# A change to a kernel

A Trainium2 kernel in Tile. Each change is traced through the code before it is run; then its result is given, and at the end why.

## The reference

~~~python
import math
import jax, jax.numpy as jnp
from jax import lax
import numpy as np
D_MODEL = 1024
BATCH = 1
SEQ = 2048
DEPTH = 1
HEAD_DIM = 64
N_Q_HEADS = 8
N_KV_HEADS = 2
GQ = N_Q_HEADS // N_KV_HEADS
WINDOW = 128
BLOCK = 128
ROPE_THETA = 10000.0
D_A = N_Q_HEADS * HEAD_DIM
D_KV = N_KV_HEADS * HEAD_DIM
CHUNK = 128
N_GROUPS = 4
D_B = D_MODEL // 2
GROUP_W = D_B // N_GROUPS
EPS = 1e-6
NEG = -1e30
SPLIT_SIZES = [D_A, D_KV, D_KV, D_A,
               D_B, D_B, D_B,
               2 * D_MODEL]
SPLIT_IDX = [int(s) for s in np.cumsum(SPLIT_SIZES)[:-1]]
D_IN = int(sum(SPLIT_SIZES))
kernel_name = "hybrid_swa_sink_gmlp_gated_block"
def _rms(x, g):
    xf = x.astype(jnp.float32)
    y = xf * lax.rsqrt(jnp.mean(xf * xf, axis=-1, keepdims=True) + EPS)
    return (y * g.astype(jnp.float32)).astype(x.dtype)
def _layernorm(x, g, b):
    xf = x.astype(jnp.float32)
    mu = jnp.mean(xf, axis=-1, keepdims=True)
    var = jnp.mean(jnp.square(xf - mu), axis=-1, keepdims=True)
    y = (xf - mu) * lax.rsqrt(var + EPS)
    return (y * g.astype(jnp.float32) + b.astype(jnp.float32)).astype(x.dtype)
def _rope(t, positions):
    half = HEAD_DIM // 2
    inv_freq = ROPE_THETA ** (-jnp.arange(half, dtype=jnp.float32) / half)
    ang = positions.astype(jnp.float32)[..., None] * inv_freq
    cos = jnp.cos(ang)[:, :, None, :]
    sin = jnp.sin(ang)[:, :, None, :]
    tf = t.astype(jnp.float32)
    t1, t2 = tf[..., :half], tf[..., half:]
    out = jnp.concatenate([t1 * cos - t2 * sin, t2 * cos + t1 * sin], axis=-1)
    return out.astype(t.dtype)
def _band(t):
    b, s, h, d = t.shape
    tb = t.reshape(b, s // BLOCK, BLOCK, h, d)
    prev = jnp.pad(tb[:, :-1], ((0, 0), (1, 0), (0, 0), (0, 0), (0, 0)))
    return jnp.concatenate([prev, tb], axis=2)
def _swa_with_sinks(q, k, v, sinks):
    b, s = q.shape[:2]
    nb = s // BLOCK
    qb = q.reshape(b, nb, BLOCK, N_KV_HEADS, GQ, HEAD_DIM)
    kb, vb = _band(k), _band(v)
    scores = jnp.einsum('bnqkgd,bnjkd->bnkgqj', qb, kb).astype(jnp.float32)
    scores = scores * (1.0 / math.sqrt(HEAD_DIM))
    qi = jnp.arange(BLOCK)[:, None]
    kj = jnp.arange(2 * BLOCK)[None, :]
    rel = qi + BLOCK - kj
    in_win = (rel >= 0) & (rel < WINDOW)
    blk = jnp.arange(nb)[:, None, None]
    valid = in_win[None] & ((blk > 0) | (kj[None] >= BLOCK))
    scores = jnp.where(valid[None, :, None, None], scores, NEG)
    sink = sinks.astype(jnp.float32).reshape(N_KV_HEADS, GQ)[None, None, :, :, None, None]
    sink = jnp.broadcast_to(sink, scores.shape[:-1] + (1,))
    probs = jax.nn.softmax(jnp.concatenate([scores, sink], axis=-1), axis=-1)[..., :-1]
    out = jnp.einsum('bnkgqj,bnjkd->bnqkgd', probs.astype(v.dtype), vb)
    return out.reshape(b, s, N_Q_HEADS * HEAD_DIM)
def _chunked_spatial_gating(u, v, ln_g, ln_b, w_s, b_s):
    b, s, _ = v.shape
    nc = s // CHUNK
    vn = _layernorm(v, ln_g, ln_b).reshape(b, nc, CHUNK, N_GROUPS, GROUP_W)
    causal = jnp.tril(jnp.ones((CHUNK, CHUNK), dtype=bool))
    w = jnp.where(causal[None], w_s, jnp.zeros((), w_s.dtype))
    sv = jnp.einsum('gts,bnsgc->bntgc', w, vn) + b_s.T[None, None, :, :, None]
    return u * sv.reshape(b, s, D_B)
def setup_inputs(seed: int = 0) -> dict:
    key = jax.random.key(seed)
    ks = jax.random.split(key, 18)
    f32 = jnp.float32
    nrm = lambda k, shape, s: jax.random.normal(k, shape, f32) * s
    x = jax.random.normal(ks[0], (BATCH, SEQ, D_MODEL), f32)
    c = jax.random.normal(ks[1], (BATCH, D_MODEL), f32)
    positions = jnp.broadcast_to(jnp.arange(SEQ, dtype=jnp.int32), (BATCH, SEQ))
    return {
        "x": x,
        "c": c,
        "positions": positions,
        "w_ada": nrm(ks[2], (DEPTH, D_MODEL, 3 * D_MODEL), 0.5 * D_MODEL ** -0.5),
        "b_ada": nrm(ks[3], (DEPTH, 3 * D_MODEL), 0.02),
        "g_pre": 1.0 + nrm(ks[4], (DEPTH, D_MODEL), 0.05),
        "g_post": 1.0 + nrm(ks[5], (DEPTH, D_MODEL), 0.05),
        "w_in": nrm(ks[6], (DEPTH, D_MODEL, D_IN), D_MODEL ** -0.5),
        "sinks": nrm(ks[7], (DEPTH, N_Q_HEADS), 1.0),
        "ln_v_g": 1.0 + nrm(ks[8], (DEPTH, D_B), 0.05),
        "ln_v_b": nrm(ks[9], (DEPTH, D_B), 0.02),
        "w_s": nrm(ks[10], (DEPTH, N_GROUPS, CHUNK, CHUNK), CHUNK ** -0.5),
        "b_s": 1.0 + nrm(ks[11], (DEPTH, N_GROUPS, CHUNK), 0.1),
        "w_proj_a": nrm(ks[12], (DEPTH, D_A, D_MODEL), D_A ** -0.5),
        "w_proj_b": nrm(ks[13], (DEPTH, D_B, D_MODEL), D_B ** -0.5),
        "w_out": nrm(ks[14], (DEPTH, D_MODEL, D_MODEL), D_MODEL ** -0.5),
    }
def reference(x, c, positions, w_ada, b_ada, g_pre, g_post, w_in, sinks,
              ln_v_g, ln_v_b, w_s, b_s, w_proj_a, w_proj_b, w_out):
    b, s, _ = x.shape
    c_act = jax.nn.silu(c)
    for l in range(DEPTH):
        ada = (c_act @ w_ada[l] + b_ada[l])[:, None, :]
        shift, scale, gate = jnp.split(ada, 3, axis=-1)
        h = _rms(x, g_pre[l]) * (1.0 + scale) + shift
        proj = h @ w_in[l]
        q, k, v, z_a, u_b, v_b, z_b, g_logits = jnp.split(proj, SPLIT_IDX, axis=-1)
        q = _rope(q.reshape(b, s, N_Q_HEADS, HEAD_DIM), positions)
        k = _rope(k.reshape(b, s, N_KV_HEADS, HEAD_DIM), positions)
        v = v.reshape(b, s, N_KV_HEADS, HEAD_DIM)
        y_a = _swa_with_sinks(q, k, v, sinks[l]) * jax.nn.silu(z_a)
        y_b = _chunked_spatial_gating(jax.nn.gelu(u_b, approximate=False),
                                      jax.nn.gelu(v_b, approximate=False),
                                      ln_v_g[l], ln_v_b[l], w_s[l], b_s[l])
        y_b = y_b * jax.nn.silu(z_b)
        gates = jax.nn.sigmoid(g_logits)
        gate_a, gate_b = jnp.split(gates, 2, axis=-1)
        merged = gate_a * (y_a @ w_proj_a[l]) + gate_b * (y_b @ w_proj_b[l])
        y = merged @ w_out[l]
        x = x + gate * _rms(y, g_post[l])
    return x
_drawn_inputs = setup_inputs
def setup_inputs(seed=0):
    import zlib
    import numpy as np
    out = dict(_drawn_inputs(seed))
    spreads = {}
    factors = {'g_post': 3.502, 'sinks': 37.504, 'ln_v_g': 8.0, 'ln_v_b': 35.317, 'b_s': 2.746}
    for name, (base, spread) in spreads.items():
        noise = np.random.default_rng([zlib.crc32(name.encode()), seed]).standard_normal(out[name].shape)
        drawn = base * np.exp(spread * noise) if base else spread * noise
        out[name] = __import__('jax').numpy.asarray(drawn.astype(out[name].dtype))
    for name, factor in factors.items():
        out[name] = (out[name] * factor).astype(out[name].dtype)
    return out
~~~

## The kernel

This version passes the check below. Parts that the changes do not touch are left out, as marked.

~~~python
import math
from contextlib import ExitStack
import concourse.bass as bass
import concourse.tile as tile
from concourse import mybir
from concourse._compat import with_exitstack
F32 = mybir.dt.float32
F32R = mybir.dt.float32r
I32 = mybir.dt.int32
AF = mybir.ActivationFunctionType
ALU = mybir.AluOpType
AX = mybir.AxisListType
P = 128
D = 1024
KT = D // P
# ... lines 16 to 20 left out
NB = SEQ // P
NEG = -1e30
EPS = 1e-6
SM = 0.125
MAGIC = 12582912.0
NPAIR = 19
LA = 3
C_C, C_BSH, C_BSC, C_GPRE, C_LNG, C_LNB, C_INV, C_SGN = 0, 8, 16, 24, 32, 36, 40, 41
NCOL = 42
def _pieces(v, bits):
    hi = round(v * 2.0**bits) / 2.0**bits
    return hi, v - hi
TWO_PI = 2.0 * math.pi
D1 = math.remainder(2.0**22, TWO_PI)
D0 = math.remainder(2.0**12, TWO_PI)
D1A, D1B = _pieces(D1, 11)
D0A, D0B = _pieces(D0, 11)
P1, P2 = _pieces(TWO_PI, 11)
BANK = ("X", "W", "Y", "X", "Y", "Z", "Y")
FRESH = (True, True, False, False, False, False, False)
NFIRST = 3
NLAST = 2
@with_exitstack
def hybrid_block(ctx: ExitStack, tc: tile.TileContext, xt, x, wada, wgate, wI, wP, wO,
                 colc, rowc, bs, sinks, ws, pos, consts, mcp, out):
    nc = tc.nc
    act, dve, pool, pe, sp = nc.scalar, nc.vector, nc.gpsimd, nc.tensor, nc.sync
    cp = ctx.enter_context(tc.tile_pool(name="cp", bufs=1))
    wp = ctx.enter_context(tc.tile_pool(name="wp", bufs=1))
    sb = ctx.enter_context(tc.tile_pool(name="sb", bufs=1))
    mp = ctx.enter_context(tc.tile_pool(name="mp", bufs=3))
    pX = ctx.enter_context(tc.tile_pool(name="pX", bufs=1, space=bass.MemoryType.PSUM))
    pb = ctx.enter_context(tc.tile_pool(name="pb", bufs=2, space=bass.MemoryType.PSUM))
    pS = ctx.enter_context(tc.tile_pool(name="pS", bufs=1, space=bass.MemoryType.PSUM))
    uid = [0]
# ... lines 56 to 62 stand in the diff
        t = wp.tile([P, 2 * 512], F32R, tag="W", name=nm("W"), bufs=BUFS["W"])
        return t.rearrange("p (a b) -> p a b", a=2)
    def T_new(dt=F32R):
        return sb.tile([P, 8 * 512], dt, tag="T", name=nm("T"), bufs=BUFS["T"])
    def flat(tag, dt=F32):
        return t2(tag, [P, 512], dt)
    def const(shape, name, dt=F32):
        return cp.tile(shape, dt, tag=name, name=name)
    def small(n, tag):
        return mp.tile([P, n], F32, tag=tag, name=nm(tag))
    def bank():
        return pb.tile([P, 512], F32, tag="b", name=nm("b"))
    def dram(name, shape):
        return tc.dram_tile(shape, F32, name=name)
    sS = [[dram(f"sS{n}_{i}", [P, 512]) for i in range(4)] for n in range(NPAIR)]
    hT = [[dram(f"hT{p}_{kt}", [P, 512]) for kt in range(4)] for p in range(7)]
    oT = {p: [dram(f"oT{p}_{kt}", [P, 512]) for kt in range(4)] for p in (1, 2, 4, 6)}
    g_s = [[dram(f"g{f}_{i}", [P, TG]) for i in range(4)] for f in range(16)]
    za_s = [dram(f"za{i}", [P, 4, TG]) for i in range(4)]
    ya_s = [dram(f"ya{i}", [P, 4, TG]) for i in range(4)]
    yb_s = [dram(f"yb{i}", [P, 4, TG]) for i in range(4)]
    m_s = [dram(f"m{i}", [P, KT, TG]) for i in range(4)]
    vb_s = [dram(f"vb{i}", [P, 4, TG]) for i in range(4)]
    vn_s = [dram(f"vn{s}", [P, 8, 512]) for s in range(NS)]
    q_s = [dram(f"q{s}", [P, 2, 4, NT]) for s in range(NS)]
    k_s = dram("k_s", [P, 2, P + SEQ])
    v_s = dram("v_s", [P, NB + 1, P])
    cs_s = [dram(f"cs{i}", [P, TG]) for i in range(2)]
    rs_s = dram("rs_s", [1, NT])
    col = const([P, 48], "col")[:, 0:NCOL]
    sp.dma_start(col, colc)
    ones = const([P, P], "ones")
    dve.memset(ones, 1.0)
    wide = ones[:, None, :].broadcast_to([P, 4, P])
    nhalf = const([P, 16], "nhalf")[:, 0:8]
# ... lines 98 to 100 left out
    ident, mC = cst[:, 0:P], cst[:, P : 2 * P]
    mcpt = const([P, P], "mcpt", I32)
    snk8 = const([P, 16], "snk8")[:, 0:8]
    AS = const([P, 2 * KT], "AS")
    A, SH = AS[:, 0:KT], AS[:, KT : 2 * KT]
    wT = const([P, 4, P], "wT")
    Tt = const([P, 4, P], "Tt")
    BK = {b: pX.tile([P, 512], F32, tag=b, name=f"bank{b}") for b in "XYZW"}
    def pow_rstd(dst, src, scale, eps=EPS):
        n = src.shape[1]
        v = small(n, "pw")
        pool.tensor_scalar(out=v, in0=src, scalar1=scale, scalar2=eps, op0=ALU.mult, op1=ALU.add)
        pool.tensor_tensor(out=dst, in0=v, in1=nhalf[:, :n], op=ALU.pow)
    def sub(o, a, b):
        dve.tensor_tensor(out=o, in0=a, in1=b, op=ALU.subtract)
    def psub(o, a, b, op=ALU.subtract):
        pool.tensor_tensor(out=o, in0=a, in1=b, op=op)
    def add(o, a, b):
        dve.tensor_tensor(out=o, in0=a, in1=b, op=ALU.add)
    def split(src, hi, lo):
        act.copy(hi, src)
        sub(lo, src, hi.bitcast(F32))
    def mm3(o, w, t, kts, start, stop):
        last = kts[-1]
        for kt in kts:
            sl = slice(kt * P, (kt + 1) * P)
            for n, (i, j) in enumerate(((0, 0), (0, 1), (1, 0))):
                pe.matmul(o, w[:, i, sl], t[:, j, kt, :], start=start and kt == kts[0] and n == 0,
                          stop=stop and kt == last and n == 2, skip_group_check=True)
# ... lines 130 to 139 left out
    def want(n):
        while cur["prep"] < min(n + 1, len(preps)):
            k = cur["prep"]
            fetch_to(k + 4)
            low_now()
            ready.append(w_of(preps[k]()))
            while cur["sum"] < min(k + 2, len(sums)):
                for f in sums[cur["sum"]]:
                    f()
                cur["sum"] += 1
            fetch_to(k + 5)
            cur["prep"] += 1
    def w_get():
        n = taken[0]
        taken[0] += 1
        want(n + LA)
        if n + LA >= len(preps):
            low_now()
        w = ready[n]
        ready[n] = None
        return w
    def w_of(src):
        w = w_new()
        act.copy(w[:, 0, :], src)
        due.append(lambda: sub(w[:, 1, :], src, w[:, 0, :].bitcast(F32)))
        return w
    hooks, slot = {}, [0]
    def later(n, f, post=False):
        hooks.setdefault((slot[0] + n, post), []).append(f)
    def do_hooks(post):
        for f in hooks.pop((slot[0], post), ()):
            f()
    def step(body):
        do_hooks(False)
        body()
        do_hooks(True)
        slot[0] += 1
    def fetch(env, key, src, tag="raw"):
        def f():
            r = flat(tag) if tag != "P" else t2("P", [P, 528])[:, 0:512]
            sp.dma_start(r if len(src.shape) == 2 else r.rearrange("p (a b) -> p a b", a=src.shape[1]), src)
            env[key] = r
        return f
    def combos(env, n, first):
# ... lines 184 to 196 stand in the diff
        def s4():
            low_now()
            second(env["A12"], env["A12"], env["A11"])
            keep(3, env["A12"])
        sums.extend([[], [s13, s2], [], [], [s4], [], []] if first else [[s13], [], [s2], [], [s4], [], []])
        preps.extend([lambda k=k: env[k] for k in ("A11", "S1", "A11", "A12", "A21", "A12", "A22")])
    def stream_fresh(quads, n=None):
        env, at = {}, len(preps)
        first = n is not None and n < NFIRST
        plan = [(0, "A11", "raw"), (1, "A21", "raw"), (1, "A22", ("P", "P", "S")[n] if first else "raw"),
                (3, "A12", "S" if first else "raw")]
        if first:
            plan.append((6, "A22", "raw"))
        for off, key, tag in plan:
            loads.append((at + off, fetch(env, key, quads[key], tag)))
        combos(env, n, first)
    def stream_stored(quads, n):
        env, at = {}, len(preps)
        srcs = (quads["A11"], sS[n][0], sS[n][1], quads["A12"], sS[n][2], sS[n][3], quads["A22"])
        for off, src in enumerate(srcs):
            loads.append((at + off, fetch(env, off, src)))
            preps.append(lambda off=off: env[off])
            sums.append([])
    def wI_quads(n):
        return {k: wI[n, i] for i, k in enumerate(("A11", "A12", "A21", "A22"))}
    def m_quads(s, i):
        a, b = m_s[2 * s], m_s[2 * s + 1]
        ts = slice(i * P, (i + 1) * P)
        return {"A11": a[:, 0:4, ts], "A12": a[:, 4:8, ts], "A21": b[:, 0:4, ts], "A22": b[:, 4:8, ts]}
    def by_product(m):
        lo = len(preps) - 7 * m
        for z in (preps, sums):
            z[lo:] = [z[lo + 7 * i + p] for p in range(7) for i in range(m)]
        mine = [(lo + ((k - lo) % 7) * m + (k - lo) // 7, f) for k, f in loads if k >= lo]
        loads[:] = [z for z in loads if z[0] < lo] + sorted(mine, key=lambda z: z[0])
    def presum(n):
        env, q = {}, wI_quads(n)
        for key in ("A11", "A21", "A22", "A12"):
            fetch(env, key, q[key], "x")()
        def s13():
            env["S1"] = flat("S")
            psub(env["S1"], env["A21"], env["A22"], ALU.add)
            psub(env["A21"], env["A11"], env["A21"])
            store(2, sS[n][0], env["S1"])
            store(2, sS[n][2], env["A21"])
        def s2():
            psub(env["A11"], env["S1"], env["A11"])
            store(2, sS[n][1], env["A11"])
        def s4():
            psub(env["A12"], env["A12"], env["A11"])
            store(2, sS[n][3], env["A12"])
# ... lines 248 to 250 left out
    for n in range(NPAIR - NLAST):
        stream_fresh(wI_quads(n), n)
        if n == NFIRST - 1:
            by_product(NFIRST)
# ... lines 255 to 260 left out
    for s in range(NS):
        for j in range(KT):
            for ab in range(2):
                env, at = {}, len(preps)
                loads.append((at, fetch(env, 0, wP[j, ab])))
                preps.append(lambda env=env: env[0])
# ... lines 267 to 272 left out
    def t_load(T, p, n, srcs):
        rs = []
        for src in srcs:
            rs.append(flat("x"))
            sp.dma_start(rs[-1], src)
        def high(k0):
            if k0 == 0:
                T[p] = t_new()
            for kt in (k0, k0 + 1):
                act.copy(T[p][:, 0, kt, :], rs[kt])
        def low(k0):
            for kt in (k0, k0 + 1):
                sub(T[p][:, 1, kt, :], rs[kt], T[p][:, 0, kt, :].bitcast(F32))
# ... lines 286 to 288 left out
    class Block:
        def __init__(self, banks, evac, tag="e"):
            self.b, self.evac, self.tag = banks, evac, tag
        def run(self, p, w, T):
            b = self.b
            mm3(b[BANK[p]], w, T[p], range(2), FRESH[p], False)
            do_hooks("mid")
            mm3(b[BANK[p]], w, T[p], range(2, 4), False, True)
            if p == 0:
                if b["W"] is not b["Y"]:
                    self.copy("Y", "X")
            elif p == 1:
                self.wsb = flat(self.tag)
                act.copy(self.wsb, b["W"])
                if b["W"] is b["Y"]:
                    self.copy("Y", "X")
            elif p == 2:
                if b["Z"] is not b["X"]:
                    self.copy("Z", "Y")
            elif p == 3:
                self.evac("11", b["X"], True)
                if b["Z"] is b["X"]:
                    self.copy("Z", "Y")
            elif p == 4:
                c = flat("e")
                add(c, b["Y"], self.wsb)
                self.evac("22", c, False)
            elif p == 5:
                add(self.wsb, b["Z"], self.wsb)
# ... lines 318 to 320 left out
        def copy(self, to, of):
            act.copy(self.b[to], self.b[of])
    def two_banks(x, y):
        return {"X": x, "Z": x, "Y": y, "W": y}
    ET = mybir.EngineType
    ctx.enter_context(tc.manual_schedule(engines={ET.PE, ET.Pool, ET.Activation, ET.DVE, ET.SP}))
    th = small(KT, "ss")
    cact = const([P, 16], "cact")[:, 0:KT]
    act.activation(out=th, in_=col[:, C_C : C_C + KT], func=AF.Tanh, scale=0.5)
    dve.scalar_tensor_tensor(out=cact, in0=th, scalar=1.0, in1=col[:, C_C : C_C + KT], op0=ALU.add, op1=ALU.mult)
    dve.tensor_scalar(out=cact, in0=cact, scalar1=0.5, scalar2=None, op0=ALU.mult)
    def warm(n):
        for _ in range(n):
            pe.matmul(BK["X"], ones, wide, start=True, stop=True, skip_group_check=True)
# ... lines 335 to 337 left out
    xh = [[None, None] for _ in range(KT)]
    for kt in range(4):
        xh[kt][1] = flat("q") if kt < 3 else ropew[:, 6, :]
        xh[kt][0] = (rg[:, 0:512], rg[:, 512:1024], wT.rearrange("p a b -> p (a b)"), Tt.rearrange("p a b -> p (a b)"))[kt]
    for kt in range(4):
        xh[4 + kt][1] = flat("x")
    for kt in range(4):
        xh[4 + kt][0] = flat("x")
    def x_load(h):
        for kt in range(KT):
            sp.dma_start(xh[kt][h], xt[0, kt][:, h * 512 : (h + 1) * 512])
    def ada_load(hf):
        for kk in range(KT):
            sp.dma_start(adaw[hf][kk // 4][:, kk % 4, :], wada[hf, kk])
    posi = ropew[:, 7, :].bitcast(I32)
    for g in range(NG):
        pool.dma_start(posi[32 * g : 32 * (g + 1), :], pos[g : g + 1, :].broadcast_to([32, TG]))
# ... lines 355 to 358 left out
    def rope_steps():
        a, n1, r, n0, s = (ropew[:, i, :] for i in range(5))
        def tsc(o, i, s1, op0, s2=None, op1=None):
            if op1 is None:
                dve.tensor_scalar(out=o, in0=i, scalar1=s1, scalar2=None, op0=op0)
            else:
                dve.tensor_scalar(out=o, in0=i, scalar1=s1, scalar2=s2, op0=op0, op1=op1)
        def stt(o, i, sc, i1):
            dve.scalar_tensor_tensor(out=o, in0=i, scalar=sc, in1=i1, op0=ALU.mult, op1=ALU.add)
        dve.tensor_copy(a, posi)
        yield
        tsc(a, a, col[:, C_INV : C_INV + 1], ALU.mult)
        yield
        tsc(n1, a, 2.0**-22, ALU.mult, MAGIC, ALU.add)
        yield
        tsc(n1, n1, -MAGIC, ALU.add)
# ... lines 375 to 377 left out
        tsc(n0, r, 2.0**-12, ALU.mult, MAGIC, ALU.add)
        yield
        tsc(n0, n0, -MAGIC, ALU.add)
# ... lines 381 to 383 left out
        tsc(a, r, MAGIC * 2.0**-11, ALU.add)
        yield
        tsc(a, a, -MAGIC * 2.0**-11, ALU.add)
# ... lines 387 to 397 left out
        dve.tensor_tensor(out=a, in0=s, in1=r, op=ALU.add)
        yield
        tsc(a, a, 1.0 / TWO_PI, ALU.mult, MAGIC, ALU.add)
        yield
        tsc(a, a, -MAGIC, ALU.add)
# ... lines 403 to 407 left out
        dve.tensor_tensor(out=r, in0=s, in1=r, op=ALU.add)
# ... lines 409 to 417 left out
        tsc(a, a, -1.0, ALU.mult, math.pi / 2, ALU.add)
        yield
        act.activation(out=a, in_=a, func=AF.Sin)
        sp.dma_start(cs_s[0], a)
    rope_it = rope_steps()
    def rope_do(n):
        for _ in range(n):
            next(rope_it, None)
    sq, rbs, rs0 = [None, None], [None, None], [None, None]
    def squares(h, kts):
        for kt in kts:
            if kt == 0:
                sq[h] = flat("e")
                act.activation(out=sq[h], in_=xh[kt][h], func=AF.Square)
            else:
                t = flat("m")
                act.activation(out=t, in_=xh[kt][h], func=AF.Square)
                add(sq[h], sq[h], t)
    def rstd(h, b):
        for i in range(4):
            pe.matmul(b[:, 2 * i : 2 * i + 2], sq[h][:, i * P : (i + 1) * P], ones[:, 0:2],
                      start=True, stop=True, skip_group_check=True)
        ss = small(4, "ss")
        dve.tensor_copy(ss, b[:, 0:8].rearrange("p (t two) -> p t two", two=2)[:, :, 0])
        rs0[h] = small(4, "rs")
        pow_rstd(rs0[h], ss, 1.0 / D)
    def rstd_out(h, b):
        for i in range(4):
            pe.matmul(b[:, i * P : (i + 1) * P], rs0[h][:, i : i + 1].broadcast_to([P, P]), ident,
                      start=True, stop=True, skip_group_check=True)
        rbs[h] = flat("e")
        act.copy(rbs[h], b)
    def xn(kt, h):
        dve.tensor_tensor(out=xh[kt][h], in0=xh[kt][h], in1=rbs[h], op=ALU.mult)
# ... lines 452 to 481 stand in the diff
        c1 = slice(kt, kt + 1)
        act.activation(out=xh[kt][h], in_=xh[kt][h], func=AF.Identity, scale=A[:, c1], bias=SH[:, c1])
    T = [None] * 7
    def t_src(p, kt):
        return (xh[kt][0], xh[kt][0], xh[kt][0], xh[kt + 4][0], xh[kt][1], xh[kt + 4][1], xh[kt + 4][0])[p]
    def t_y(p, kt):
        if p < 4:
            h_raw(kt + 4 * (p > 1), (0, 1, 1, 0)[p])
    def t_d(p, kt):
        if p in (1, 2, 4, 6):
            a = (None, xh[kt][1], xh[kt + 4][1], None, xh[kt + 4][1], None, xh[kt + 4][0])[p]
            b = xh[kt][1] if p == 4 else xh[kt][0]
            sub(t_src(p, kt), a, b)
    def t_hi(p, kt):
        if kt == 0 and T[p] is None:
            T[p] = t_new()
        act.copy(T[p][:, 0, kt, :], t_src(p, kt))
    def t_lo(p, kt):
        sub(T[p][:, 1, kt, :], t_src(p, kt), T[p][:, 0, kt, :].bitcast(F32))
    def t_part(p, i):
        if i < 4:
            t_y(p, i)
        if 1 <= i < 5:
            t_d(p, i - 1)
            t_hi(p, i - 1)
# ... lines 507 to 536 stand in the diff
            g = 2 * s + h
            for i, key in enumerate("cs"):
                t = flat("m")
                for r in range(4):
                    at = 64 * (r // 2) + r % 2
                    sp.dma_start(t[at : at + 64 : 2, :] if at < 64 else t[at:P:2, :], cs_s[i][32 * g : 32 * (g + 1), :])
                if key == "s":
                    later(3, lambda t=t: act.activation(out=t, in_=t, func=AF.Copy, scale=col[:, C_SGN : C_SGN + 1]))
                ropet[key, h] = t
    def setup_sgu():
        sp.dma_start(wT, ws)
        sp.dma_start(Tt.rearrange("p g t -> p (g t)"), bs.broadcast_to([P, 512]))
        def mask():
            pool.affine_select(out=wT, in_=wT, pattern=[[0, 4], [1, P]], compare_op=ALU.is_ge, fill=0.0,
                               base=0, channel_multiplier=-1)
        def go():
            rw = bank()
            pe.matmul(rw, ones, wT.rearrange("p g t -> p (g t)"), start=True, stop=True)
            later(1, lambda: fin(rw))
        def fin(rw):
            for g in range(4):
                dve.scalar_tensor_tensor(out=Tt[:, g, :], in0=rw[:, g * P : (g + 1) * P],
                                         scalar=col[:, C_LNB + g : C_LNB + g + 1], in1=Tt[:, g, :],
                                         op0=ALU.mult, op1=ALU.add)
        later(3, mask)
        later(5, go, True)
    def zero_heads():
        z = flat("S")
        pool.memset(z, 0.0)
        sp.dma_start(k_s[:, :, 0:P], z[:, 0 : 2 * P].rearrange("p (a b) -> p a b", a=2))
        sp.dma_start(v_s[:, 0, :], z[:, 0:P])
    def half(key):
        return int(key[1]) - 1
    def ft(key):
        return int(key[0]) - 1
    def store(n, dst, t):
        later(n, lambda: sp.dma_start(dst, t))
    def ev_vb(s, c0):
        def ev(key, src, psum):
            t = flat("e") if psum else src
# ... lines 577 to 579 left out
    def ln_step(s, i):
# ... lines 581 to 583 left out
        def turn():
            st["b"] = bank()
            for c in range(4):
                pe.transpose(st["b"][:, c * P : (c + 1) * P], t[:, c, :], ident)
# ... lines 588 to 593 left out
        def norm():
            mv, rv = st["mv"]
            vn = flat("q")
# ... lines 597 to 601 left out
    def rope_finish(h, R, put_out, wait):
        st = {}
        def turn():
            st["hi"] = flat("x", F32R)
# ... lines 606 to 608 left out
        def mix():
            psub(st["rot"], st["rot"], ropet["s", h], ALU.mult)
            dve.tensor_tensor(out=R, in0=R, in1=ropet["c", h], op=ALU.mult)
        def both():
            add(R, R, st["rot"])
            act.copy(st["hi"], R)
        def low():
            sub(R, R, st["rot"])
# ... lines 617 to 621 left out
    def rope_in(src, psum, tag):
        if not psum:
            return src
        R = flat(tag)
        act.copy(R, src)
        return R
    def ev_kv(s):
        def ev(key, src, psum):
# ... lines 630 to 636 left out
            else:
                t = src
                if psum:
                    t = flat("e")
                    act.copy(t, src)
                def turn():
                    b = bank()
                    for c in range(4):
                        pe.transpose(b[:, c * P : (c + 1) * P], t[:, c * P : (c + 1) * P], ident)
                    def out_():
                        o = flat("qS"[s])
                        act.copy(o, b)
# ... lines 649 to 661 left out
    def silu2(src, dst, psum, then=None):
        act.activation(out=dst, in_=src, func=AF.Tanh, scale=0.5)
        def go():
            dve.scalar_tensor_tensor(out=dst, in0=dst, scalar=1.0, in1=src, op0=ALU.add, op1=ALU.mult)
# ... lines 666 to 668 left out
    def ev_za(s, g0):
        def ev(key, src, psum):
            t = flat("e")
# ... lines 672 to 674 left out
    def ev_g(s, j):
        def ev(key, src, psum):
            t = flat("e") if psum else src
# ... lines 678 to 684 left out
    def ev_uz(s, c, st):
        def sv(h):
            b = bank()
# ... lines 688 to 690 left out
        def sv_out(h, b):
            t = flat("x")
            dve.scalar_tensor_tensor(out=t.rearrange("p (c t) -> p c t", c=4),
                                     in0=b.rearrange("p (c t) -> p c t", c=4),
                                     scalar=col[:, C_LNG + c : C_LNG + c + 1],
                                     in1=Tt[:, c, None, :].broadcast_to([P, 4, P]), op0=ALU.mult, op1=ALU.add)
# ... lines 697 to 704 left out
        def ev(key, src, psum):
            h = half(key)
            if ft(key) == 0:
                t = flat("e") if psum else src
# ... lines 709 to 712 left out
            else:
                t = st["z", h] = flat("e")
                silu2(src, t, psum, (lambda: fin(h)) if ("u", h) in st else None)
        return ev
    def att_block(b):
# ... lines 718 to 735 left out
        def scores(kv):
            q, k = st.pop(("qk", kv))
            S = pS.tile([P, 2, 512], F32, tag="s", name=nm("s"))
            for g in range(4):
                o = S[:, g // 2, (g % 2) * 256 : (g % 2 + 1) * 256]
                pe.matmul(o, q[:, g, :], k[:, 0, :], start=True, stop=False)
                pe.matmul(o, q[:, g, :], k[:, 1, :], start=False, stop=True)
            st["S", kv] = S.rearrange("p b (k j) -> p (b k) j", k=2)
        def top(kv):
            S4 = st["S", kv]
            if b == 0:
                dve.memset(S4[:, :, 0:P], NEG)
            dve.copy_predicated(S4[:, :, 0:P], mcpt[:, None, :].broadcast_to([P, 4, P]), S4[:, :, P : 2 * P])
# ... lines 749 to 753 left out
        def exps(kv, gs):
# ... lines 755 to 757 left out
            for g in gs:
                act.activation(out=st["P", kv][:, g, :], in_=st["S", kv][:, g, 0 : P + 1], func=AF.Exp, scale=SM,
# ... lines 760 to 767 left out
        def trans(kv):
            t = st["t", kv] = bank()
            for g in range(4):
                pe.transpose(t[:, g * P : (g + 1) * P], st["P", kv][:, g, 0:P], ident)
        def masks(kv):
            t = st["t", kv]
            pc, pp = flat("m"), flat("m")
            dve.tensor_tensor(out=pc.rearrange("p (m j) -> p m j", m=4), in0=t.rearrange("p (m j) -> p m j", m=4),
                              in1=mC[:, None, :].broadcast_to([P, 4, P]), op=ALU.mult)
            sub(pp, t, pc)
            st["pv", kv] = (pp, pc)
        def pv():
            o, v = bank(), st["v"]
# ... lines 781 to 799 left out
    def h1_stats(i):
        for h in range(2):
            t = flat("S")
# ... lines 803 to 805 left out
    def h1_rstd():
        ss, rs = small(8, "ss"), small(8, "rs")
        s2 = ss1.rearrange("p (i two) -> p i two", two=2)
        psub(ss, s2[:, :, 0], s2[:, :, 1], ALU.add)
        pow_rstd(rs, ss, 1.0 / D)
        pool.dma_start(rs_s.rearrange("o (t p) -> p (o t)", p=P), rs)
        pool.dma_start(rg, rs_s.broadcast_to([P, NT]))
    def h1_step(kt):
        hs = []
        for k in (kt, kt + 4):
            for h in range(2):
                hs.append(flat("x"))
# ... lines 818 to 821 left out
        def shifted(i):
            k = kt + 4 * (i // 2)
            act.activation(out=hs[i], in_=hs[i], func=AF.Identity, scale=A[:, k : k + 1], bias=SH[:, k : k + 1])
# ... lines 825 to 828 left out
    def keep_T(dst, kt, hs, plain, n):
        a1, a2, b1, b2 = hs
        st = {}
        def one(key, a, b, p):
            def f():
                st[key] = flat("S")
                psub(st[key], a, st[b] if isinstance(b, str) else b)
# ... lines 836 to 845 left out
    def o_step(kt):
        hs = []
        for k in (kt, kt + 4):
            for h in range(2):
                hs.append(flat("x"))
                sp.dma_start(hs[-1], wO[k][:, h * 512 : (h + 1) * 512])
        keep_T(oT, kt, hs, False, 3)
    def gate_step(kk):
        for h in range(2):
            w = flat("S")
            sp.dma_start(w, wgate[kk][:, h * 512 : (h + 1) * 512])
            o = rg[:, h * 512 : (h + 1) * 512]
            def go(w=w, o=o):
                if kk == 0:
                    dve.tensor_scalar(out=o, in0=w, scalar1=cact[:, 0:1], scalar2=None, op0=ALU.mult)
                else:
                    dve.scalar_tensor_tensor(out=o, in0=w, scalar=cact[:, kk : kk + 1], in1=o, op0=ALU.mult, op1=ALU.add)
            later(3, go)
    def gate_end(h):
        sl = slice(h * 512, (h + 1) * 512)
        bg, gp = flat("S"), flat("S")
        sp.dma_start(bg, rowc[0:1, sl].broadcast_to([P, 512]))
        sp.dma_start(gp, rowc[1:2, sl].broadcast_to([P, 512]))
        o = rg[:, sl]
        def go():
            b = bank()
            pe.matmul(b, ones, o, start=True, stop=True)
            later(1, lambda: fin(b))
        def fin(b):
            dve.tensor_tensor(out=o, in0=b, in1=bg, op=ALU.add)
# ... lines 876 to 886 left out
    def g_load(s, j):
        for h in range(2):
            ga, gb = flat("m"), flat("e")
# ... lines 890 to 892 left out
    def gated(t, b):
        dve.scalar_tensor_tensor(out=t, in0=t, scalar=1.0, in1=b, op0=ALU.add, op1=ALU.mult)
    def merge(s, j, h):
        ga, gb = gts.pop((s, j, h))
        add(ga, ga, gb)
        store(1, m_s[2 * s + h][:, j, :], ga)
    def run_all():
        nonlocal T
        for s in range(NS):
            uz = [{} for _ in range(4)]
            kinds = [lambda: ev_vb(s, 0), lambda: ev_vb(s, 2), lambda: ev_kv(s), lambda: ev_q(s, 0), lambda: ev_g(s, 0),
                     lambda: ev_q(s, 2), lambda: ev_za(s, 0), lambda: ev_za(s, 2)]
            kinds += [lambda c=c: ev_uz(s, c, uz[c]) for c in range(4)]
            kinds += [lambda j=j: ev_g(s, j) for j in range(1, 8)]
            if s == 0:
                later(19, setup_sgu)
                later(22, zero_heads)
            later((18, 12)[s], lambda s=s: load_rope(s))
            for i in range(8):
                later((22, 17)[s] + 3 * i, lambda i=i: ln_step(s, i))
            for c in range(4):
                later(52 + 7 * c, lambda c=c: uz_load(s, c, uz[c]))
            for i in range(8):
                for off, post, f in att_block(s * 8 + i):
                    later(62 + 8 * i + off, f, post)
            if s == 0:
                for i in range(8):
                    later(30 + 5 * i, lambda i=i: h1_stats(i))
                later(71, h1_rstd)
                for kt in range(4):
                    later(76 + 10 * kt, lambda kt=kt: h1_step(kt))
                for i in range(NLAST):
                    later(91 + 10 * i, lambda i=i: presum(NPAIR - NLAST + i))
            else:
                for kk in range(KT):
                    later(30 + 7 * kk, lambda kk=kk: gate_step(kk))
                for h in range(2):
                    later(87 + 4 * h, lambda h=h: gate_end(h))
                for kt in range(4):
                    later(86 + 8 * kt, lambda kt=kt: o_step(kt))
            n0 = 0
            if s == 0:
                n0 = NFIRST
                S = pS.tile([P, 2, 512], F32, tag="s", name=nm("s"))
# ... lines 937 to 951 stand in the diff
                    later(3, lambda kt=kt: xn(4 + kt, 1), True)
                later(4, lambda: dve.tensor_scalar(out=snk8, in0=snk8, scalar1=1.0 / SM, scalar2=None, op0=ALU.mult))
                for i in range(6):
                    later(4, lambda i=i: t_part(2, i), i > 2)
                for p in range(3, 7):
                    for i, (n, post) in enumerate(((-3, True), (-3, True), (-2, False), (-2, True), (-1, False), (-1, True))):
                        later(3 * p + n, lambda p=p, i=i: t_part(p, i), post)
                for n in range(5, 15):
                    later(n, lambda n=n: rope_do(1 if n < 14 else 3))
                for p in range(7):
                    for i in range(NFIRST):
                        w = w_get()
                        step(lambda: blks[i].run(p, w, T))
            for n in range(n0, NPAIR - NLAST):
                blk = Block(BK, kinds[n]())
                for p in range(7):
                    w = w_get()
                    step(lambda: blk.run(p, w, T))
            bks = [two_banks(BK["X"], BK["W"]), two_banks(BK["Y"], BK["Z"])]
            blks = [Block(bks[i], kinds[NPAIR - NLAST + i]()) for i in range(NLAST)]
            nT = [None] * 7
            for p in range(7):
                if s == 0:
                    t_load(nT, p, 2, hT[p])
                elif p < 4:
                    t_load(nT, p, 2, yab(0, p))
                for i in range(NLAST):
                    w = w_get()
                    step(lambda: blks[i].run(p, w, T))
            T = nT
        for s in range(NS):
            Y4, nT = T, [None] * 7
            g_load(s, 0)
            for j in range(KT):
                if j % 2 == 0:
                    bk = [BK["X"], BK["Y"], BK["Z"], BK["W"]]
                else:
                    S = pS.tile([P, 2, 512], F32, tag="s", name=nm("s"))
                    bk = [S[:, 0, :], bank(), S[:, 1, :], bank()]
                for p in range(4):
                    if p % 2 == 0:
                        w = w_get()
                    if p == 3 and j + 1 < KT:
                        g_load(s, j + 1)
                    if s == 0:
                        if j in (1, 2, 3) and p == 0:
                            t_load(nT, j - 1, 2, yab(1, j - 1))
                        elif j == KT - 1 and p == 0:
# ... lines 1000 to 1002 left out
                    elif j == KT - 1:
# ... lines 1004 to 1010 left out
            T = nT
        for s in range(NS):
            for i in range(4):
                blk = Block(BK, ev_out(s, i))
                for p in range(7):
                    w = w_get()
                    step(lambda: blk.run(p, w, T))
# ... lines 1018 to 1022 left out
    def ev_out(s, i):
        st = {}
        for r in range(2):
            row = s * 8 + r * 4 + i
            st[r] = ([], small(2, "yss"), {})
            def get(r=r, row=row):
                for f in range(2):
                    st[r][0].append(flat("x"))
                    sp.dma_start(st[r][0][f], x[row][:, f * 512 : (f + 1) * 512])
            later(1 + r, get)
        def ev(key, src, psum):
            r, f = ft(key), half(key)
            xr, ss, ys = st[r]
            junk = flat("m")
            act.activation(out=junk, in_=src, func=AF.Square, accum_out=ss[:, f : f + 1])
            y = ys[f] = flat("e") if psum else src
# ... lines 1039 to 1041 left out
        def scale_of(r):
            xr, ss, ys = st[r]
            e0, v, ry = small(1, "e0"), small(1, "pw"), small(1, "ry")
            pool.tensor_scalar(out=e0, in0=ss[:, 0:1], scalar1=1.0 / D, scalar2=16.0 * EPS, op0=ALU.mult, op1=ALU.add)
            pool.tensor_scalar(out=v, in0=ss[:, 1:2], scalar1=1.0 / D, scalar2=e0, op0=ALU.mult, op1=ALU.add)
            pool.tensor_tensor(out=ry, in0=v, in1=nhalf[:, 0:1], op=ALU.pow)
            later(1, lambda: finish(r, ry))
        def finish(r, ry):
            xr, ss, ys = st[r]
            row = s * 8 + r * 4 + i
            for f in range(2):
                dve.scalar_tensor_tensor(out=xr[f], in0=ys[f], scalar=ry, in1=xr[f], op0=ALU.mult, op1=ALU.add)
# ... lines 1054 to 1056 left out
def _layout(inputs):
# ... lines 1058 to 1062 left out
    r["xt"] = f(x.reshape(NS, NT, KT, P).transpose(0, 2, 3, 1))
    r["x"] = f(x.reshape(NB, P, D))
    wada = a["w_ada"][0].reshape(KT, P, 3, KT, P)
    r["wada"] = f(wada[:, :, :2].reshape(KT, P, 2, 2, 512).transpose(3, 0, 1, 2, 4)).reshape(2, KT, P, 1024)
    r["wgate"] = f(wada[:, :, 2]).reshape(KT, P, D)
# ... lines 1068 to 1078 left out
    for j in range(1, KT):
        cols += gates(j)
    q = np.concatenate(cols, axis=1).reshape(2, 4, P, NPAIR, 2, P)
    r["wI"] = f(q.transpose(3, 4, 0, 2, 1, 5)).reshape(NPAIR, 4, P, 512)
    pa = a["w_proj_a"][0][heads].reshape(4, P, KT, P)
    pb = a["w_proj_b"][0].reshape(4, P, KT, P)
    r["wP"] = f(np.stack([pa, pb]).transpose(3, 0, 2, 1, 4)).reshape(KT, 2, P, 512)
    r["wO"] = f(a["w_out"][0].reshape(KT, P, D))
    col = np.zeros((P, NCOL), np.float32)
    ba = a["b_ada"][0].reshape(3, KT, P)
    col[:, C_C : C_C + 8] = a["c"][0].reshape(KT, P).T
    col[:, C_BSH : C_BSH + 8] = ba[0].T
    col[:, C_BSC : C_BSC + 8] = ba[1].T
    col[:, C_GPRE : C_GPRE + 8] = a["g_pre"][0].reshape(KT, P).T
    col[:, C_LNG : C_LNG + 4] = a["ln_v_g"][0].reshape(4, P).T
    col[:, C_LNB : C_LNB + 4] = a["ln_v_b"][0].reshape(4, P).T
    inv = np.float32(10000.0) ** (-np.arange(32, dtype=np.float32) / np.float32(32))
    col[:, C_INV] = np.tile(inv, 4)
    col[:, C_SGN] = np.tile(np.float32([-1.0, 1.0]), 64)
    r["colc"] = col
    r["rowc"] = f(np.stack([a["b_ada"][0][2048:], a["g_post"][0]]))
    r["bs"] = f(a["b_s"][0].reshape(1, 512))
    r["sinks"] = f(a["sinks"][0].reshape(1, 8))
    r["ws"] = f(a["w_s"][0].transpose(2, 0, 1))
    r["pos"] = f(a["positions"].reshape(NG, TG))
    i = np.arange(P)
    le = (i[:, None] <= i[None, :]).astype(np.float32)
    r["consts"] = f(np.concatenate([np.eye(P, dtype=np.float32), le], axis=1))
    r["mcp"] = (i[None, :] <= i[:, None]).astype(np.int32)
    return r
_ORDER = ["xt", "x", "wada", "wgate", "wI", "wP", "wO", "colc", "rowc", "bs", "sinks", "ws", "pos", "consts", "mcp"]
def kernel(**inputs):
    import numpy as _np
    import concourse.bacc as _bacc
    import concourse.tile as _tile
# ... lines 1114 to 1120 stand in the diff
        arrays[f"in_{name}"] = a
        args.append(nc.dram_tensor(f"in_{name}", a.shape, _mybir.dt.from_np(a.dtype), kind="ExternalInput").ap())
    args.append(nc.dram_tensor("out_0", (SEQ, D), _mybir.dt.float32, kind="ExternalOutput").ap())
    with _tile.TileContext(nc) as tc:
        hybrid_block(tc, *args)
    r = _run(nc, [arrays], core_ids=[0])
    return r.results[0]["out_0"].reshape(1, SEQ, D)
~~~

## The check

Each version is built for the chip and then run in the instruction-level simulator with its race detector on. The run must end, and the outputs must be finite and agree with the reference within bounds. A version can fail by a data race, a semaphore race, a deadlock, NaN or inf, wrong values, a read of memory that it has not written, or a refusal by the build. The simulator fills memory that was never written with NaN and refuses most reads of bytes that still belong to an earlier tile. Tile gives a tile its slot at its first write; tiles of one tag take their slots in the order in which the code first writes them, while other ready work may be reordered; a deadlock over slots is found when the kernel is built.

## Change 1, to the kernel above

~~~diff
--- before.py
+++ after.py
@@ -56,7 +56,7 @@
     def nm(s):
         uid[0] += 1
         return f"{s}_{uid[0]}"
-    BUFS = {"T": 7, "W": 4, "raw": 6, "S": 4, "e": 6, "m": 4, "x": 8, "q": 3, "v": 1, "P": 2}
+    BUFS = {"T": 7, "W": 4, "raw": 8, "S": 4, "e": 6, "m": 4, "x": 10, "q": 5, "v": 1, "P": 2}
     def t2(tag, shape, dt=F32):
         return sb.tile(shape, dt, tag=tag, name=nm(tag), bufs=BUFS[tag])
     def w_new():
@@ -184,13 +184,16 @@
         def keep(i, t):
             if n is not None:
                 later(1, lambda: sp.dma_start(sS[n][i], t))
+        second = sub if first else psub
         def s13():
             s1 = env["S1"] = flat("S")
-            psub(s1, env["A21"], env["A22"], ALU.add)
-            psub(env["A21"], env["A11"], env["A21"])
+            if first:
+                add(s1, env["A21"], env["A22"])
+            else:
+                psub(s1, env["A21"], env["A22"], ALU.add)
+            second(env["A21"], env["A11"], env["A21"])
             keep(0, s1)
             keep(2, env["A21"])
-        second = sub if first else psub
         def s2():
             second(env["A11"], env["S1"], env["A11"])
             keep(1, env["A11"])
@@ -452,30 +455,26 @@
     rows = {}
     def ada_row(hf, kks):
         if hf not in rows:
-            rows[hf] = [bank(), bank()]
+            rows[hf] = bank()
         for kk in kks:
             for i in range(2):
-                pe.matmul(rows[hf][i][0:64, :], cact[:, kk : kk + 1].broadcast_to([P, 64]),
+                pe.matmul(rows[hf][64 * i : 64 * (i + 1), :], cact[:, kk : kk + 1].broadcast_to([P, 64]),
                           adaw[hf][kk // 4][:, kk % 4, i * 512 : (i + 1) * 512],
                           start=kk == 0, stop=kk == KT - 1, skip_group_check=True)
     def ada_rows_out(hf):
-        rows[hf, "sb"] = rs = [flat("e"), flat("e")]
-        for i in range(2):
-            act.copy(rs[i][0:64, :], rows[hf][i][0:64, :])
+        rows[hf, "sb"] = flat("e")
+        act.copy(rows[hf, "sb"], rows[hf])
     def ada_fin(hf):
-        rs = rows[hf, "sb"]
         o = bank()
-        for i in range(2):
-            for kt in range(4):
-                c = (i * 4 + kt) * 2
-                pe.matmul(o[:, c : c + 2], rs[i][0:64, kt * P : (kt + 1) * P], ident[0:64, 0:2],
-                          start=True, stop=True, skip_group_check=True)
-        o2 = o[:, 0:16].rearrange("p (n two) -> p n two", two=2)[:, :, 0]
+        for kt in range(4):
+            pe.matmul(o[:, 2 * kt : 2 * kt + 2], rows[hf, "sb"][:, kt * P : (kt + 1) * P], ident[:, 0:P:64],
+                      start=True, stop=True, skip_group_check=True)
+        o2 = o[:, 0:8].rearrange("p (n two) -> p two n", two=2)
         c4 = slice(4 * hf, 4 * hf + 4)
         def tt(dst, a, b, op):
             dve.tensor_tensor(out=dst, in0=a, in1=b, op=op)
-        tt(SH[:, c4], o2[:, 0:4], col[:, C_BSH + 4 * hf : C_BSH + 4 * hf + 4], ALU.add)
-        tt(A[:, c4], o2[:, 4:8], col[:, C_BSC + 4 * hf : C_BSC + 4 * hf + 4], ALU.add)
+        tt(SH[:, c4], o2[:, 0], col[:, C_BSH + 4 * hf : C_BSH + 4 * hf + 4], ALU.add)
+        tt(A[:, c4], o2[:, 1], col[:, C_BSC + 4 * hf : C_BSC + 4 * hf + 4], ALU.add)
         dve.scalar_tensor_tensor(out=A[:, c4], in0=A[:, c4], scalar=1.0, in1=col[:, C_GPRE + 4 * hf : C_GPRE + 4 * hf + 4],
                                  op0=ALU.add, op1=ALU.mult)
     def h_raw(kt, h):
@@ -507,30 +506,32 @@
         if i >= 2:
             t_lo(p, i - 2)
     T[0], T[1] = t_new(), t_new()
-    rope_do(10)
     squares(0, range(KT))
-    warm(8)
+    warm(10)
     ada_row(0, range(0, 1))
     rstd(0, BK["Z"])
     rope_do(6)
-    ada_row(0, range(1, 4))
+    ada_row(0, range(1, 2))
     rstd_out(0, BK["W"])
-    ada_row(0, range(4, 8))
+    ada_row(0, range(2, 8))
     for kt in range(KT):
         xn(kt, 0)
-    want(NFIRST - 1)
+    want(0)
     low_now()
+    rope_do(5)
+    squares(1, range(2))
     ada_load(1)
     cur["cap"] = 1 << 30
     sp.dma_start(mcpt, mcp)
     sp.dma_start(snk8, sinks.broadcast_to([P, 8]))
     ada_rows_out(0)
-    squares(1, range(2))
     warm(2)
     ada_fin(0)
+    squares(1, range(2, 4))
     for i in range(6):
         t_part(0, i)
-    squares(1, range(2, KT))
+    want(NFIRST - 1)
+    squares(1, range(4, KT))
     ropet = {}
     def load_rope(s):
         for h in range(2):
@@ -937,15 +938,15 @@
                 bks = [two_banks(BK["X"], BK["W"]), two_banks(BK["Y"], BK["Z"]), two_banks(S[:, 0, :], S[:, 1, :])]
                 blks = [Block(bks[i], kinds[i](), "mme"[i]) for i in range(NFIRST)]
                 def second_half():
-                    rstd(1, BK["Z"])
-                    ada_row(1, range(3))
+                    ada_row(1, range(2))
                     rstd_out(1, BK["W"])
                     for kt in range(4):
                         xn(kt, 1)
                     for i in range(6):
                         t_part(1, i)
-                    ada_row(1, range(3, 8))
+                    ada_row(1, range(2, 8))
                     ada_rows_out(1)
+                later(2, lambda: rstd(1, BK["Z"]), "mid")
                 later(2, second_half, True)
                 later(3, lambda: ada_fin(1), "mid")
                 for kt in range(4):
@@ -1114,7 +1115,7 @@
     from concourse import mybir as _mybir
     from concourse.bass_utils import run_bass_kernel_spmd as _run
     data = _layout(inputs)
-    nc = _bacc.Bacc("TRN2", target_bir_lowering=False, num_devices=1)
+    nc = _bacc.Bacc("TRN2", target_bir_lowering=False, num_devices=1, dynamic_dma_scratch_size=4096)
     arrays, args = {}, []
     for name in _ORDER:
         a = data[name]
~~~

### Trace

1. Hunks in order.
- `BUFS`: raw 6→8, x 8→10, q 3→5.
- `combos`: the first pairs' `s13` moves from Pool to DVE; `second` is defined earlier.
- `ada_row`, `ada_rows_out`, `ada_fin`: two half-filled banks and two "e" tiles become one of each. Rows 0:64 hold shift and 64:128 hold scale, and the selector becomes `ident[:, 0:P:64]`.
- Prologue: `rope_do(10)` goes, `rope_do(6)` stays, `rope_do(5)` is added. `warm`, `want`, `ada_row` and `squares` are regrouped.
- `second_half`: `rstd(1, BK["Z"])` moves to a "mid" hook at slot 2.
- `Bacc(...)`: `dynamic_dma_scratch_size=4096`.

2. Space. The growth is 2+2+2 = 6 tiles of 512·4 = 2048 B, so 12288 B. The Trainium skill's SBUF page gives the DMA-descriptor scratch as 16 KiB per partition. If 4096 is the new size in the same unit, 16384−4096 = 12288 B come back and the growth is met exactly.

3. Does the smaller scratch still hold the Pool DMAs? At 16 B per descriptor, 4096 B hold 256 per ring partition. The printed Pool DMA with the most descriptors is `pool.dma_start(rs_s.rearrange("o (t p) -> p (o t)", p=P), rs)`: 128·8 = 1024 elements, one descriptor each, about 64 per engine over 16 engines. No overflow appears.

4. `s13` on DVE. `add(s1, env["A21"], env["A22"])` comes before `second(env["A21"], env["A11"], env["A21"])`, so S1 takes the unmodified A21. `second` is bound before `s13` runs. The operands are SBUF fp32 tiles of 128 partitions. The values equal the Pool form.

5. Does one matmul's start clear the other half of `rows[hf]`? For i=0 the output is partitions 0:64, quadrants 0 and 1; for i=1 it is 64:128, quadrants 2 and 3. On the skill's PSUM page, start clears the bank times the quadrants written, so kk=0, i=1 leaves i=0's bits alone. Starts occur at kk=0 only; kk=7 closes both. Output start partition 64 with M=64 is a legal column position.

6. `act.copy(rows[hf, "sb"], rows[hf])` reads 128 partitions, all written. In `ada_fin`, the matmul sums rs[k, m]·ident[k, 64c] over k, giving row 0 for c=0 and row 64 for c=1. `wada` is laid out (half, kt, p, shift/scale, 512), so row 0 is shift and row 64 is scale. `o[:, 0:8]` viewed "p two n" gives [P,4] for `o2[:, 0]` and `o2[:, 1]`. The four starts in one bank clear bits only, and nothing accumulates afterwards. Values are right.

7. `rstd(1, BK["Z"])` at mid of slot 2. Slots 0, 1, 2 are p=0 with i=0, 1, 2. Block 1 has {"X": Y, "W": Z}; its p=0 writes BK Y, and Z is first needed at p=1, slot 4, with `FRESH[1]` True. Block 2 is then in S[:, 0, :], another bank. `rstd_out(1, BK["W"])` stays at slot 2 post, before block 0 writes W at slot 3. `sq[1]` is complete, since `squares(1, range(4,KT))` precedes `run_all`. This closes.

8. Tag "e" first writes: sq0, rbs0, sq1, sb0, rbs1, sb1 make six of six. Block 2's `wsb` is seventh at slot 5, and sq0 has been dead since `rstd(0)`. Splitting `want(2)` into `want(0)` and `want(NFIRST - 1)` keeps the order inside the stream. `want(0)` runs sums 0 and 1, which are empty after `by_product(3)`; `s13` of pair 0 sits at index 3. The lines of `fetch_to` and the cap are left out, so nothing is drawn from them.

9. Does the rope generator still finish? `rope_do(n)` calls `next` n times. Before: 10 + 6 in the prologue, then `for n in range(5, 15)` with `rope_do(1 if n < 14 else 3)`: 9 + 3 = 12. Total 28. After: 6 + 5 + 12 = 23.

10. How many calls does it need? With `def rope_steps` at line 359, the printed yields fall at 369, 371, 373, 379, 385, 399, 401 and 419, eight in all. The left-out runs sit between single-line operations:
- 375-377 and 381-383, three lines each: a yield, the `stt` that removes the n1 or n0 multiple, a yield. 2+2.
- 387-397, eleven lines: the low piece of r and the four products with D1A, D1B, D0A, D0B are five operations; with six yields that fills eleven.
- 403-407, five lines: products with P1 and P2, three yields.
- 409-417, nine lines: the sine path with its store, and the absolute value; about four yields.

That is 8+4+6+3+4 = 25 yields, so 26 calls. The exact text is not printed, but the alternation fits every run's length. The old tail of 3 calls at n=14 agrees: 16+9 = 25 calls came before it, so a need of 23 or fewer would have left those three idle.

11. Could another caller make up the difference? The prologue from `T[0], T[1] = t_new(), t_new()` to `load_rope` is in the hunk, and the hook loop is printed unchanged. No other printed line advances `rope_it`. Completing within 23 calls would need three hidden yields fewer than the pattern gives.

12. Consequence. Call 23 ends about three segments short. The final segment holds `act.activation(out=a, in_=a, func=AF.Sin)` and `sp.dma_start(cs_s[0], a)`. The generator stays suspended, so neither is emitted. `cs_s[0]` is a DRAM tile with no other printed writer.

13. First reader. `later((18, 12)[s], lambda s=s: load_rope(s))` fires for s=0 at slot 18, and `for i, key in enumerate("cs")` starts with i=0: `sp.dma_start(..., cs_s[i][32 * g : 32 * (g + 1), :])` loads the cosine table from `cs_s[0]`. Those bytes were never written. The result would feed `in1=ropet["c", h]` in `mix`, but the read itself comes first.

14. Weighing. The ada packing, the bank move, the tag counts and the scratch size close. The shortened rope schedule does not: 23 calls against about 26, leaving the cosine store unissued on every schedule. Non-finite values would only follow from that read. The expected first failure is a read of never-written DRAM. The remaining doubt lies in the yields that are not printed.

Verdict before the run: it reads memory that it has not written, or goes out of bounds (chance of passing: 14 in 100).

### Result

The version produced NaN or inf.

~~~text
NonfiniteError: cs0_288 has 16384 nan elements, 100%
~~~

## Trying a fix

Steps 9 to 13 found this fault. The name `cs0_288` is the DRAM tile of `cs_s[0]`, and 16384 = 32·512 is one slice read by `load_rope`, wholly unwritten. The change cut the prologue's `rope_do` calls from 16 to 11; the hooks still assume 16.

~~~diff
--- before.py
+++ after.py
@@ -519,5 +519,5 @@
     want(0)
     low_now()
-    rope_do(5)
+    rope_do(10)
     squares(1, range(2))
     ada_load(1)
~~~

The prologue again makes 6 + 10 = 16 calls and the hooks add 12, so the total is 28 as in the passing version. Each hook resumes the same rope step as before, and `cs_s[0]` is stored by slot 14, ahead of slot 18. No tile or byte is added. The remaining risk is a second fault, hidden so far, in the bank moves, the prefetch order or the smaller scratch. Chance of passing: 88 in 100.

The patched version passed the check.

The run confirms that 28 calls again reach the cosine store and that no second fault stops this version in the simulator; it was not run on a chip. The patch cures the fault. It gives up the change's cut of five rope calls in the prologue, but keeps their later placement. A larger last count in `rope_do(1 if n < 14 else 3)`, 8 for 3, would give the same total; that was not run.

## Why change 1 failed

The deciding rule comes from the code: a generator emits nothing beyond the `yield` at which it is suspended, so a store in its last segment exists only if enough `next` calls are made. Before the change the total of 28 calls protected these lines. Calls beyond the end are harmless, since `next(rope_it, None)` then returns its default. A chip would be harmed too: it would load whatever lay in that DRAM as cosines and rotate q and k wrongly (not run).

The trace in hindsight. The cause is the one that the trace named. Steps 9 to 13 decided it. Step 10 filled left-out lines by pattern; its 25 yields and 26 calls remain a guess. The patched version passes with 28 calls and the failing one made 23, which only places the need between 24 and 28, so step 12's "about three segments short" is open between one and five.

Step 14 put non-finite values after the read: "Non-finite values would only follow from that read". The checker instead reported NaN in the cosine table's own data, with no separate refusal of an unwritten read.

The packing, bank, tag and scratch steps name no second fault, and the patched version keeps those lines and passes.

To carry over. When a change regroups calls that advance a generator emitting instructions, total the `next` calls before and after, and confirm that the last segment, here a store, is reached before its first reader.
